# A change to a kernel

A Trainium2 kernel in raw Bass. Each change is traced through the code before it is run; then its result is given, and at the end why.

## The inputs

From the reference program:

~~~python
D_MODEL = 1024
BATCH = 1
SEQ = 512
DEPTH = 4
CHUNK = 64
N_MIXERS = 3
RMS_EPS = 1e-6
ROPE_THETA = 500000.0
NEG_INF = -1e30
D_FF = 4 * D_MODEL
MLA_HEADS = 8
MLA_NOPE = 128
MLA_ROPE = 64
MLA_V = 128
MLA_Q_LORA = 384
MLA_KV_LORA = 256
Q_BLOCK = 128
LRU_WIDTH = D_MODEL
LRU_BLOCKS = 8
LRU_BLOCK = LRU_WIDTH // LRU_BLOCKS
CONV_WIDTH = 4
LRU_C = 8.0
SWA_Q_HEADS = 16
SWA_KV_HEADS = 4
SWA_HEAD_DIM = D_MODEL // SWA_Q_HEADS
SWA_ROT_DIM = SWA_HEAD_DIM // 4
SWA_WINDOW = 128
SWA_WIN_CHUNKS = SWA_WINDOW // CHUNK
N_MLA_LAYERS = (DEPTH + 2) // 3
N_LRU_LAYERS = (DEPTH + 1) // 3
N_SWA_LAYERS = DEPTH // 3
kernel_name = 'hybrid_mla_rglru_swa_chunk_causal'
~~~

The reference program's inputs, by name, type and shape:

~~~text
x: float32 [1, 512, 1024]
positions: int32 [1, 512]
norm_mix: float32 [4, 1024]
norm_mlp: float32 [4, 1024]
norm_final: float32 [1024]
mla_w_in: float32 [2, 1024, 704]
mla_q_norm: float32 [2, 384]
mla_kv_norm: float32 [2, 256]
mla_w_uq: float32 [2, 384, 1536]
mla_w_ukv: float32 [2, 256, 2048]
mla_w_o: float32 [2, 1024, 1024]
lru_w_in: float32 [1, 1024, 2048]
lru_conv_w: float32 [1, 4, 1024]
lru_conv_b: float32 [1, 1024]
lru_w_rgate: float32 [1, 8, 128, 128]
lru_b_rgate: float32 [1, 1024]
lru_w_igate: float32 [1, 8, 128, 128]
lru_b_igate: float32 [1, 1024]
lru_lambda: float32 [1, 1024]
lru_w_out: float32 [1, 1024, 1024]
swa_w_in: float32 [1, 1024, 1536]
swa_b_in: float32 [1, 1536]
swa_sinks: float32 [1, 16]
swa_w_o: float32 [1, 1024, 1024]
swa_b_o: float32 [1, 1024]
mlp_w1: float32 [4, 1024, 4096]
mlp_w2: float32 [4, 4096, 1024]
~~~

## The kernel

This version passes the check below. Parts that the changes do not touch are left out, as marked.

~~~python
from contextlib import ExitStack
import numpy as np
import concourse.bass as bass
from concourse import mybir
ALU = mybir.AluOpType
ACT = mybir.ActivationFunctionType
AX = mybir.AxisListType
F32 = mybir.dt.float32
F32R = mybir.dt.float32r
I32 = mybir.dt.int32
P = 128
D = 1024
T = 512
KC = D // P
# ... lines 15 to 36 left out
PAIR = 2 * T
# ... lines 38 to 40 left out
BLOCK = 2 * T
# ... lines 42 to 80 left out
def turn_parts():
# ... lines 82 to 84 left out
    for bits in (14, 26, 38, 50):
        unit = 1 << (200 - bits)
        part = (left + unit // 2) // unit
        parts.append(part / (1 << bits))
# ... lines 89 to 94 left out
class Operand:
    def __init__(self, role, raw, others=(), made=None):
        self.role, self.raw, self.others, self.made = role, raw, others, made
def weight_plan():
    raws, ops, raw_starts = [], [], []
    sums = 0
    phase = 0
    def plain(u):
        raw = Raw(u, phase)
        raws.append(raw)
        ops.append(Operand("tail" if u[0] == "mla_in_tail" else "plain", raw))
        raw.freed = len(ops)
# ... lines 107 to 110 left out
    def seven(i, at):
        nonlocal sums
        a, q, e, b = (Raw(("w1_block", i, half, at + n, BLOCK), phase, True)
                      for half, n in ((0, 0), (0, HALF), (1, HALF), (1, 0)))
        raws.extend((a, q, e, b))
        ops.append(Operand("A11", a, (q,)))
# ... lines 117 to 125 stand in the diff
        sums += 4
    def mlp(i):
        for s in range(SLICES):
            for g in range(2):
                if s == g == 0:
# ... lines 131 to 156 left out
    for phase, (kind, i) in enumerate(PHASES):
        raw_starts.append(len(raws))
        {"mla": lambda: mla(i), "lru": lru, "swa": swa, "mlp": lambda: mlp(i), "final": lambda: None}[kind]()
    raw_starts.append(len(raws))
# ... lines 161 to 164 left out
        raw.after = free_at[raw.slot]
# ... lines 166 to 168 left out
    return raws, ops, raw_starts
EXTRA = 2
# ... lines 171 to 176 left out
    def add(self, name, k=1):
        self.n[name] = self.n.get(name, 0) + k
    def now(self, name):
        return self.n.get(name, 0)
def need(eng, sem, value):
    if not isinstance(value, int) or value > 0:
        eng.wait_ge(sem, value)
def trunk(nc, A):
    raws, ops, raw_starts = weight_plan()
    with ExitStack() as ctx:
# ... lines 187 to 190 left out
        psum = ctx.enter_context(nc.psum_tensor("psum", [P, 4 * PAIR], F32))
# ... lines 192 to 195 left out
        u_hi = sb("u_hi", [P, KC * T], F32R)
        with nc.sbuf_tensor("u_lo_f32", [P, KC * T], F32) as u_lo_f32:
            pass
        u_lo = sb("u_lo", [P, KC * T], F32R)
# ... lines 200 to 223 left out
        def chunk(t, k, n=1):
            return t[:, k * T:(k + n) * T]
# ... lines 226 to 232 left out
        mlp_m = cut(("turned", 6 * BLOCK), ("relu", 2 * PAIR), ("tables", 1792 + T), ("raw", EXTRA * BLOCK))
        assert 8 * BLOCK + T + 1792 + EXTRA * BLOCK <= ARENA
        c11, c21, c12, c22 = (chunk(mlp_m["relu"], n) for n in range(4))
        first_tokens, other_tokens = chunk(mlp_m["relu"], 0, 2), chunk(mlp_m["relu"], 2, 2)
# ... lines 237 to 240 left out
        T4 = H12
        def block_chunk(t, k):
            half = t[:, k // 4 * 2 * BLOCK:(k // 4 + 1) * 2 * BLOCK]
            return half.rearrange("p (j k t) -> p k j t", j=2, k=4)[:, k % 4]
        first_half, other_half = u_hi_f32[:, 2 * BLOCK:4 * BLOCK], u_lo_f32[:, 2 * BLOCK:4 * BLOCK]
        def of_tokens(half, j):
            return half.rearrange("p (k j t) -> p j k t", j=2, t=HALF)[:, j]
# ... lines 248 to 253 stand in the diff
            if raw.slot < SLOTS:
                return w_raw[:, raw.slot * UNIT:raw.slot * UNIT + raw.unit[-1]]
            at = raw.slot - SLOTS
            return mlp_m["raw"][:, at * BLOCK:(at + 1) * BLOCK]
# ... lines 258 to 294 left out
        def area(a):
            return psum[:, a * PAIR:(a + 1) * PAIR]
        def bank(a, b=0):
            return psum[:, a * PAIR + b * T:a * PAIR + (b + 1) * T]
# ... lines 299 to 314 left out
        turned_made = sem("turned_made")
        turned_hi_done = sem("turned_hi_done")
        turned_ready = sem("turned_ready")
        c_copied = sem("c_copied")
        c_added = sem("c_added")
# ... lines 320 to 322 left out
        psum_done = sem("psum_done")
        area_free = [sem(f"area_free{a}") for a in range(5)]
# ... lines 325 to 330 left out
        root_done = sem("root_done")
# ... lines 332 to 341 left out
        u_ready = sem("u_ready")
        x_ready = sem("x_ready")
# ... lines 344 to 352 left out
        vec_step = sem("vec_step")
# ... lines 354 to 397 left out
        UHI = [chunk(u_hi, k) for k in range(KC)]
        ULO = [chunk(u_lo, k) for k in range(KC)]
# ... lines 400 to 412 left out
        jobs = {"adds": 0}
# ... lines 414 to 420 left out
        def _(sp):
# ... lines 422 to 444 left out
            def load():
                raw = raws[c.now("raw")]
                u, landed = raw.unit, w_loaded[raw.slot]
                need(sp, w_ready, raw.after)
# ... lines 449 to 457 left out
                elif u[0] == "mla_uq":
# ... lines 459 to 505 left out
        def _(pe):
            c = Counts()
            def claim(a):
                need(pe, area_free[a], c.now(f"area{a}"))
# ... lines 510 to 581 left out
            def norm_sums(a, spare=0):
                def run():
                    if spare:
                        need(pe, area_free[a], c.now(f"area{a}"))
# ... lines 586 to 588 left out
                    c.add("sums")
                    pe.wait_ge(sums_hi_done, c.now("sums"))
                    nc.tensor.matmul(to, ones_r[:, :], ssq_hi[:, :], start=True, stop=False)
                    pe.wait_ge(sums_lo_done, c.now("sums"))
# ... lines 593 to 630 left out
            def units_of_u(kp):
                pe.wait_ge(u_ready, c.now("u_ready") + (2 if kp < 2 else 4))
            def down(g):
                square_group((0, 1) if g == 0 else (2, 3), UHI, ULO, units_of_u if g == 0 else anything)
                if g == 1:
                    c.add("u_ready", 4)
            def seven_products(g, layer):
                xy, own = (0, 1) if g == 0 else (2, 3)
                r = c.now("rounds")
                c.add("rounds")
                def group(to, tokens, begun):
                    next_unit_ready()
                    wh, wl = unit()
                    for m in range(2):
                        for k in range(4):
                            at = slice(k * HALF + m * P, k * HALF + (m + 1) * P)
                            kt = slice(k * HALF, (k + 1) * HALF)
                            mm = product(to[:, m * HALF:(m + 1) * HALF], (wh[:, at], wl[:, at]),
                                         (tokens[0][:, kt], tokens[1][:, kt]), not begun and m == k == 0,
                                         m == 1 and k == 3, skip=True)
                    mm.then_inc(unit_done, 1)
                    c.add("tensor_unit")
                claim(xy)
                group(bank(xy, 0), H11, False)
                claim(own)
                jobs["round", r] = c.now(f"area{xy}"), c.now(f"area{own}")
                pe.wait_ge(turned_ready, 4 * layer + 2)
                group(bank(own, 0), T3, False)
                pe.wait_ge(c_copied, 3 * r + 1)
                pe.wait_ge(turned_ready, 4 * layer + 3)
                group(bank(xy, 0), T2, True)
                group(bank(xy, 1), H21, False)
                pe.wait_ge(c_copied, 3 * r + 2)
                group(bank(xy, 0), T1, True)
                pe.wait_ge(c_copied, 3 * r + 3)
                pe.wait_ge(turned_ready, 4 * layer + 4)
                group(bank(own, 0), T4, True)
                pe.wait_ge(c_added, 2 * r + 2)
                group(bank(xy, 0), H22, True)
            def mlp(layer, last):
                square_group((0, 1), BLOCK_HI, BLOCK_LO, h_chunks, {3: norm_sums(3, 1)}, blocks=True)
                c.add("h", 8)
                for s in range(SLICES):
                    if s:
                        seven_products(0, layer)
                    seven_products(1, layer)
# ... lines 677 to 686 left out
            def turn_x(b):
# ... lines 688 to 690 left out
                if b == 0:
                    pe.wait_ge(x_ready, 4 * (SLICES * sum(k == "mlp" for k, _ in PHASES) - 1))
# ... lines 693 to 695 left out
            def down_by_rows():
                claim(0)
                for kp in range(4):
# ... lines 699 to 701 left out
                    elif kp == 3:
# ... lines 703 to 731 left out
                c.add("u_ready", 4)
                jobs["last u"] = c.now("u_ready")
# ... lines 734 to 736 left out
            def mla(j):
# ... lines 738 to 740 left out
                for kq in range(2):
                    next_unit_ready()
                    wh, wl = (w.rearrange("p (a n) -> p a n", n=256) for w in unit())
                    for kk in range(4):
                        k = 4 * kq + kk
                        if k == KC - 1 and j == 0:
                            rotary_angles(0, 2)()
                            jobs["mla", j, "tables area"] = c.now("area2")
# ... lines 749 to 790 left out
                def latent_sums():
                    claim(3)
                    jobs["mla", j, "sums area"] = c.now("area3")
# ... lines 794 to 800 left out
                    summed("sums")
# ... lines 802 to 835 left out
                def scores(i):
# ... lines 837 to 867 left out
                    jobs["mla", j, "scores areas", i] = c.now("area2"), c.now("area3")
# ... lines 869 to 890 left out
                def weighted(i):
                    pe.wait_ge(area_free[2], c.now("area2"))
# ... lines 893 to 976 left out
                jobs["mla", j, "before out"] |= {name: c.now(name) for name in ("psum_done", "area2", "area3", "area4")}
# ... lines 978 to 980 left out
            def lru():
# ... lines 982 to 985 left out
                jobs["xb", 3], jobs["xb", 2] = c.now("area3"), c.now("area2")
# ... lines 987 to 994 left out
                def gates_and_input(g):
# ... lines 996 to 1001 left out
                    jobs["gate", g] = c.now("area2"), c.now("area3")
# ... lines 1003 to 1006 left out
                for g, kp in LRU_OUT:
                    pe.wait_ge(u_ready, c.now("u_ready") + kp + 1)
# ... lines 1009 to 1023 left out
                c.add("u_ready", 4)
            def swa():
# ... lines 1026 to 1085 left out
                def transposes(i):
# ... lines 1087 to 1096 left out
                    jobs["swa", "turned area", i] = c.now("area2")
                def weighted(i):
                    pe.wait_ge(area_free[2], jobs["swa", "turned area", i])
# ... lines 1100 to 1166 left out
                jobs["swa", "before out"] |= {name: c.now(name) for name in ("psum_done", "area2", "area3", "area4")}
# ... lines 1168 to 1174 left out
            for n, (kind, i) in enumerate(PHASES):
                if kind == "mla":
                    mla(i)
                elif kind == "mlp":
                    mlp(i, last=n + 2 == len(PHASES))
                elif kind == "lru":
                    lru()
                elif kind == "swa":
                    swa()
                passed.append(dict(c.n))
        @block.vector
        def _(dve):
            c = Counts()
            def link(ins):
                ins.then_inc(vec_step, 1)
                c.add("vec_step")
                dve.wait_ge(vec_step, c.now("vec_step"))
            def free(ins, a):
                ins.then_inc(area_free[a], 1)
                c.add(f"area{a}")
            def exact(t):
                return t.bitcast(F32)
            def split(n):
                for _ in range(n):
                    if c.now("unit") == len(ops):
                        return
                    op = ops[c.now("unit")]
                    tile = raw_tile(op.raw)
                    at = c.now("unit") % SLOTS * UNIT
                    to = slice(at, at + op.raw.unit[-1])
                    dve.wait_ge(w_hi_done, c.now("unit") + 1)
                    if op.role == "tail":
                        raw, high, low = (w.rearrange("p (a n) -> p a n", a=4) for w in (tile, w_hi[:, to], w_lo[:, to]))
                        nc.vector.tensor_tensor(low[:, :, 0:P], raw[:, :, 0:P], exact(high[:, :, 0:P]), ALU.subtract)
                        ropes = slice(P, P + ROPE)
                        ins = nc.vector.tensor_tensor(high[:, :, P + ROPE:], raw[:, :, ropes],
                                                      exact(high[:, :, ropes]), ALU.subtract)
                    else:
                        ins = nc.vector.tensor_tensor(w_lo[:, to], tile, exact(w_hi[:, to]), ALU.subtract)
                    ins.then_inc(w_ready, 1)
                    c.add("unit")
                    if op.role == "A11":
                        a21, = op.others
                        dve.wait_ge(w_loaded[a21.slot], a21.landed)
                        nc.vector.tensor_tensor(tile, tile, raw_tile(a21), ALU.add).then_inc(sums_made, 1)
                    elif op.role == "A11+A21":
                        a22, _ = op.others
                        dve.wait_ge(w_loaded[a22.slot], a22.landed)
                        nc.vector.tensor_tensor(tile, tile, raw_tile(a22), ALU.add).then_inc(sums_made, 1)
                    elif op.role == "A11+A21+A22":
# ... lines 1225 to 1231 stand in the diff
                c.add("psum_done")
                dve.wait_ge(psum_done, c.now("psum_done"))
            def units_passed(n):
                c.add("tensor_unit", n)
                dve.wait_ge(unit_done, c.now("tensor_unit"))
            def prepare(p, gain, blocks=False):
                for k in (2 * p, 2 * p + 1):
# ... lines 1239 to 1243 left out
                    nc.vector.scalar_tensor_tensor(out=low, in0=rows, scalar=col(*gain(k)),
                                                   in1=exact(high), op0=ALU.mult, op1=ALU.subtract
# ... lines 1246 to 1251 left out
            def root_ready():
                c.add("root")
                dve.wait_ge(root_done, c.now("root"))
            def sums_lo():
                c.add("sums")
                dve.wait_ge(sums_hi_done, c.now("sums"))
                nc.vector.tensor_tensor(ssq_lo, ssq[:, :], exact(ssq_hi), ALU.subtract).then_inc(sums_lo_done, 1)
            def norm_rows():
                sum_ready()
                root_ready()
                free(nc.vector.tensor_scalar(var[:, :], bank(2), 1.0 / D, EPS, ALU.mult, ALU.add), 2)
                link(nc.vector.reciprocal(root[:, :], root[:, :]))
                newton(rstd[:, :], root[:, :], var[:, :], rstd2[:, :])
            def norm_var():
# ... lines 1266 to 1272 stand in the diff
            def by_tokens(to, row):
                dve.wait_ge(const_loaded, 32)
                blocks = var[:, :].rearrange("p (b n) -> p b n", b=QB)
                link(nc.vector.tensor_tensor(blocks, row[:, :].rearrange("p (b n) -> p b n", b=QB),
                                             ident.unsqueeze(1).to_broadcast([P, QB, P]), ALU.mult))
# ... lines 1278 to 1282 left out
            def diagonal(to, t, ready):
                nc.vector.tensor_tensor(to[:, :].rearrange("p (b n) -> p b n", b=QB),
                                        ident.unsqueeze(1).to_broadcast([P, QB, P]),
                                        exact(t).unsqueeze(2).to_broadcast([P, QB, P]), ALU.mult).then_inc(ready, 1)
            def norm_columns(out, a, n, inner=False, scale=1.0, spread=True):
                sum_ready()
                if inner:
                    free(nc.vector.scalar_tensor_tensor(out=var4, in0=bank(a)[:, 0:QB], scalar=1.0 / n, in1=rstd2_4,
                                                        op0=ALU.mult, op1=ALU.mult), a)
                else:
                    free(nc.vector.tensor_scalar(var4, bank(a)[:, 0:QB], 1.0 / n, None, ALU.mult), a)
                dve.wait_ge(area_free[a], c.now(f"area{a}"))
                nc.vector.tensor_scalar(var4, var4, EPS, None, ALU.add).then_inc(var_ready, 1)
                root_ready()
# ... lines 1297 to 1304 left out
                link(nc.vector.tensor_tensor(scales_lo, out, exact(scales_hi), ALU.subtract))
                diagonal(diag_lo, scales_lo, diag_lo_ready)
                if not inner:
                    link(nc.vector.tensor_tensor(rstd2_4, rstd4, rstd4, ALU.mult))
            def spread_in(to, a=2):
                sum_ready()
                free(nc.vector.tensor_copy(to, bank(a)), a)
                dve.wait_ge(area_free[a], c.now(f"area{a}"))
# ... lines 1313 to 1325 stand in the diff
                    if q == 0:
                        sum_ready()
                    else:
                        units_passed(4)
                    free(nc.vector.tensor_tensor(two(other_tokens), two(area(a)), twice(rstd2[:, :]), ALU.mult), a)
                    dve.wait_ge(area_free[a], c.now(f"area{a}"))
                    nc.vector.tensor_tensor(chunk(x, 2 * a, 2), chunk(x, 2 * a, 2), other_tokens, ALU.add
                                            ).then_inc(x_ready, 1)
                    dve.wait_ge(x_ready, jobs["adds"] + 1)
                    jobs["adds"] += 1
            def add_rows(g, b):
                if g == 1:
                    dve.wait_ge(last_bank, b + 1)
                elif b == 0:
                    sum_ready()
                elif b == 2:
# ... lines 1342 to 1347 left out
            def rows_down():
# ... lines 1349 to 1356 left out
                dve.wait_ge(x_ready, 4 * (SLICES * sum(k == "mlp" for k, _ in PHASES) - 1))
                dve.wait_ge(u_ready, jobs["last u"])
# ... lines 1359 to 1367 left out
            def turned_lo(to, source):
                c.add("turned_hi")
                dve.wait_ge(turned_hi_done, c.now("turned_hi"))
                nc.vector.tensor_tensor(by_chunk(to[1]), source, exact(by_chunk(to[0])), ALU.subtract
                                        ).then_inc(turned_ready, 1)
            def product_passed():
                c.add("tensor_unit")
                dve.wait_ge(unit_done, c.now("tensor_unit"))
            def u_lo_of(g, j):
                c.add("u_hi")
                dve.wait_ge(u_hi_done, c.now("u_hi"))
                block = (first_tokens, other_tokens)[j]
                nc.vector.tensor_tensor(tokens_of(u_lo, g, j), by_chunk(block), exact(tokens_of(u_hi, g, j)),
                                        ALU.subtract).then_inc(u_ready, 1)
            def seven_products(g):
                xy, own = (0, 1) if g == 0 else (2, 3)
                r = c.now("rounds")
# ... lines 1385 to 1396 stand in the diff
                dve.wait_ge(c_copied, 3 * r + 1)
                nc.vector.tensor_tensor(c11, bank(xy, 1), c11, ALU.add).then_inc(c_added, 1)
                split(1)
                product_passed()
                dve.wait_ge(c_copied, 3 * r + 3)
                nc.vector.tensor_tensor(c22, c22, bank(xy, 0), ALU.subtract).then_inc(c_added, 1)
                split(1)
                product_passed()
                free(nc.vector.tensor_tensor(c21, bank(own, 0), c21, ALU.subtract), own)
                split(1)
                u_lo_of(g, 0)
# ... lines 1408 to 1413 stand in the diff
                nc.vector.tensor_tensor(b11, b11, b12, ALU.subtract).then_inc(turned_made, 1)
                sums_lo()
                c.add("gained", 4)
                dve.wait_ge(gained_done, c.now("gained"))
                nc.vector.tensor_tensor(b12, b12, b22, ALU.subtract).then_inc(turned_made, 1)
                split(1)
                turned_lo(T1, b11)
                turned_lo(T3, b12)
                nc.vector.scalar_tensor_tensor(out=b11, in0=b11, scalar=-1.0, in1=b22, op0=ALU.mult,
                                               op1=ALU.subtract).then_inc(turned_made, 1)
# ... lines 1424 to 1441 stand in the diff
                    if s + 1 == SLICES:
                        break
                    split(4)
                    add_scaled(0)
                    split(4)
# ... lines 1447 to 1456 left out
            def add_product(gain, bias=None, units=(4, 4)):
                for g in range(2):
                    for q in range(2):
# ... lines 1460 to 1464 left out
                        if bias is None:
                            free(nc.vector.tensor_tensor(chunk(x, 2 * a, 2), chunk(x, 2 * a, 2), area(a), ALU.add), a)
                        else:
# ... lines 1468 to 1472 left out
                            free(add, a)
# ... lines 1474 to 1476 left out
            def rotate(rows, swapped, a, scratch, wide=False):
                f = two if wide else (lambda t: t)
                tab = (lambda t: twice(t[:, :])) if wide else (lambda t: t[:, :])
                free(nc.vector.tensor_tensor(f(scratch), f(swapped), tab(sin), ALU.mult), a)
# ... lines 1481 to 1488 left out
            def head_lo(o_hi, o_lo):
# ... lines 1490 to 1492 left out
                free(nc.vector.tensor_tensor(o_lo, bank(3, 1), exact(o_hi), ALU.subtract), 4)
            def mla(j, gain):
# ... lines 1495 to 1505 left out
                def lo(t, a, b):
                    g = col("q_norm", 3 * j + t) if t < 3 else col("kv_norm", 2 * j + t - 3)
                    c.add("u_hi")
                    dve.wait_ge(u_hi_done, c.now("u_hi"))
                    return nc.vector.scalar_tensor_tensor(out=ULO[t], in0=bank(a, b), scalar=g, in1=exact(UHI[t]),
                                                          op0=ALU.mult, op1=ALU.subtract)
                c.add("psum_done")
                c.add("tensor_unit", 4)
                for t in range(4):
                    ins = lo(t, t // 2, t % 2)
                    if t % 2:
                        free(ins, t // 2)
# ... lines 1518 to 1523 left out
                free(nc.vector.tensor_tensor(k_raw, bank(3, 1), rope, ALU.add), 3)
# ... lines 1525 to 1530 left out
                def query_lo(n):
# ... lines 1532 to 1534 left out
                    nc.vector.tensor_tensor(chunk(q_lo, at, 2), area(0), exact(chunk(q_hi, at, 2)), ALU.subtract
# ... lines 1536 to 1545 left out
                def key_rope_lo():
                    c.add("rope_hi")
                    dve.wait_ge(rope_hi_done, c.now("rope_hi"))
                    nc.vector.tensor_tensor(ROPE_KLO, k_raw, exact(ROPE_KHI), ALU.subtract)
                def latent_scales():
                    done("sums")
# ... lines 1552 to 1555 left out
                    dve.wait_ge(area_free[3], jobs["mla", j, "sums area"])
                    nc.vector.tensor_scalar(var8, var8, EPS, None, ALU.add).then_inc(var_ready, 1)
                    root_ready()
# ... lines 1559 to 1562 left out
                    nc.vector.tensor_tensor(scales_lo, token_scale, exact(scales_hi), ALU.subtract
# ... lines 1564 to 1575 left out
                def query_rope_lo(n):
# ... lines 1577 to 1580 left out
                    nc.vector.tensor_tensor(ROPE_Q[s][down, :], q_raw[up, :], exact(ROPE_Q[s][up, :]), ALU.subtract)
                    nc.vector.tensor_tensor(ROPE_Q[s + 1][up, :], q_raw[down, :], exact(ROPE_Q[s + 1][down, :]),
                                            ALU.subtract).then_inc(ropes_ready, 1)
# ... lines 1584 to 1587 left out
                def key_lo(n):
# ... lines 1589 to 1591 left out
                    nc.vector.tensor_tensor(chunk(h_lo, at, 2), k_wide, exact(chunk(h_hi, at, 2)), ALU.subtract
# ... lines 1593 to 1694 left out
            def lru(gain):
# ... lines 1696 to 1703 left out
                def fill_pads(g):
                    for k in range(4 * g, 4 * g + 4):
                        if k == 0:
                            sum_ready()
                        elif k == 2:
                            units_passed(4)
                        elif k == 4:
                            dve.wait_ge(xc_done, 4)
                            sum_ready()
                        elif k == 6:
                            units_passed(4)
                        a = (0, 1, 3, 2)[k // 2]
                        ins = nc.vector.tensor_tensor(pads[k % 4][:, 3:], bank(a, k % 2), rstd[:, :], ALU.mult)
                        if k % 2:
                            free(ins, a)
                    dve.wait_ge(area_free[a], c.now(f"area{a}"))
                def conv(k):
                    pad, out = pads[k % 4], chunk(m["xc"], k)
                    dve.wait_ge(tap_done, k + 1)
                    for w in range(1, 4):
                        ins = nc.vector.scalar_tensor_tensor(out=out, in0=pad[:, w:w + T], scalar=col("conv_w", 8 * w + k),
# ... lines 1725 to 1728 left out
                def gate_in(g, q):
# ... lines 1730 to 1733 left out
                    free(nc.vector.tensor_tensor(two(gate[2 * g + q]), two(area(2 + q)),
                                                 twice(rstd[:, :]), ALU.mult), 2 + q)
                def decay(k):
                    r, i, t = rit[k % 4]
                    dve.wait_ge(decay_in, k + 1)
                    ins = nc.vector.scalar_tensor_tensor(out=r, in0=r, scalar=1.0, in1=t, op0=ALU.add, op1=ALU.mult)
# ... lines 1740 to 1761 left out
                def y_lo(p):
                    c.add("u_hi")
                    dve.wait_ge(u_hi_done, c.now("u_hi"))
                    nc.vector.tensor_tensor(chunk(u_lo, 2 * p, 2), gate[p],
                                            exact(chunk(u_hi, 2 * p, 2)), ALU.subtract).then_inc(u_ready, 1)
# ... lines 1767 to 1815 left out
            def swa(gain):
# ... lines 1817 to 1845 left out
                free(nc.vector.tensor_tensor(two(kraw), two(area(0)), twice(rstd[:, :]), ALU.mult), 0)
                dve.wait_ge(extra_loaded, 32)
                for t in range(QB):
                    ins = nc.vector.scalar_tensor_tensor(out=m["v"][:, t * 256:(t + 1) * 256],
# ... lines 1850 to 1852 left out
                free(ins, 1)
# ... lines 1854 to 1913 left out
            def final():
                for b in range(QB):
# ... lines 1916 to 1921 left out
                    root_ready()
# ... lines 1923 to 1932 left out
            def first_lo(k):
# ... lines 1934 to 1936 left out
                nc.vector.scalar_tensor_tensor(out=LO[k], in0=chunk(x, k), scalar=col(*gains(-1)(k)),
                                               in1=exact(HI[k]), op0=ALU.mult, op1=ALU.subtract).then_inc(h_ready, 1)
# ... lines 1939 to 1950 left out
            nc.vector.tensor_tensor(w_lo[:, 0:T], w_raw[:, 0:T], exact(w_hi[:, 0:T]), ALU.subtract
# ... lines 1952 to 1954 left out
            nc.vector.tensor_tensor(w_lo[:, T:PAIR], w_raw[:, T:PAIR], exact(w_hi[:, T:PAIR]), ALU.subtract
# ... lines 1956 to 1962 left out
            for n, (kind, i) in enumerate(PHASES):
# ... lines 1964 to 1967 left out
                for name in ("psum_done", "tensor_unit", "area0", "area1", "area2", "area3", "area4"):
                    assert c.now(name) == passed[n].get(name, 0), (kind, i, name, c.now(name), passed[n])
        @block.scalar
        def _(act):
# ... lines 1972 to 1977 left out
            nc.scalar.activation(ones_r[:, :], ones[:, :], ACT.Copy).then_inc(ones_rounded, 1)
            act.wait_ge(cols_loaded, 16)
            def link(ins):
                ins.then_inc(act_step, 1)
                c.add("act_step")
                act.wait_ge(act_step, c.now("act_step"))
            def split(n):
                for _ in range(n):
                    if c.now("unit") == len(ops):
                        return
                    op = ops[c.now("unit")]
                    at = c.now("unit") % SLOTS * UNIT
                    to = slice(at, at + op.raw.unit[-1])
                    if op.made is None:
                        act.wait_ge(w_loaded[op.raw.slot], op.raw.landed)
                    else:
                        act.wait_ge(sums_made, op.made)
                    need(act, unit_done, c.now("unit") + 1 - SLOTS)
                    nc.scalar.activation(w_hi[:, to], raw_tile(op.raw), ACT.Copy).then_inc(w_hi_done, 1)
                    c.add("unit")
# ... lines 1998 to 2003 left out
            def gained(k, gain, blocks=False):
                to, rows = (BLOCK_HI[k], two(chunk(x, k))) if blocks else (HI[k], chunk(x, k))
                nc.scalar.activation(to, rows, ACT.Copy, scale=col(*gain(k))).then_inc(h_hi_done, 1)
# ... lines 2007 to 2026 left out
            def sums_hi():
                act.wait_ge(squares_added, c.now("squares_added"))
                nc.scalar.activation(ssq_hi, ssq[:, :], ACT.Copy).then_inc(sums_hi_done, 1)
            def norm_root(sums=bank(2)):
                sum_ready()
                nc.scalar.activation(root[:, :], sums, ACT.Sqrt, bias=eps_col, scale=1.0 / D).then_inc(root_done, 1)
# ... lines 2033 to 2036 left out
                nc.scalar.activation(root4, var4, ACT.Sqrt).then_inc(root_done, 1)
            def spread_passed():
                c.add("psum_done")
            def relu_of(q):
                if q == 0:
# ... lines 2042 to 2052 stand in the diff
                c.add("tensor_unit", 4)
                c.add("x_ready", 2)
            def rows_down():
                def x_rows(b):
                    act.wait_ge(x_turned, b + 1)
                    nc.scalar.activation(rows[b], area(2 + b % 2), ACT.Copy).then_inc(area_free[2 + b % 2], 1)
# ... lines 2059 to 2074 left out
            def turned_hi(to, source):
                c.add("turned")
                act.wait_ge(turned_made, c.now("turned"))
                nc.scalar.activation(by_chunk(to[0]), source, ACT.Copy).then_inc(turned_hi_done, 1)
            def product_passed():
                c.add("tensor_unit")
                act.wait_ge(unit_done, c.now("tensor_unit"))
            def u_hi_of(g, j):
                block = (first_tokens, other_tokens)[j]
                link(nc.scalar.activation(block, block, ACT.Square))
                nc.scalar.activation(tokens_of(u_hi, g, j), by_chunk(block), ACT.Copy).then_inc(u_hi_done, 1)
            def seven_products(g):
                xy, own = (0, 1) if g == 0 else (2, 3)
                r = c.now("rounds")
                c.add("rounds")
                product_passed()
# ... lines 2091 to 2103 stand in the diff
                product_passed()
                nc.scalar.activation(c21, bank(xy, 0), ACT.Copy).then_inc(c_copied, 1)
                act.wait_ge(u_ready, c.now("u_ready"))
                need(act, x_ready, c.now("x_ready"))
                nc.scalar.activation(c22, bank(own, 0), ACT.Copy).then_inc(c_copied, 1)
                split(1)
                c.add("tensor_unit", 3)
                split(2)
                act.wait_ge(c_added, 2 * r + 2)
                link(nc.scalar.activation(c22, c22, ACT.Relu))
                split(1)
                act.wait_ge(area_free[own], jobs["round", r][1])
                link(nc.scalar.activation(first_tokens, first_tokens, ACT.Relu))
                u_hi_of(g, 0)
                product_passed()
# ... lines 2119 to 2124 stand in the diff
                    half = first_half if k < 4 else other_half
                    nc.scalar.activation(chunk(half, k % 4), chunk(x, k), ACT.Copy, scale=col(*gains(n)(k))
                                         ).then_inc(gained_done, 1)
            def mlp(n, gain):
                if PHASES[n - 1][0] != "mla":
# ... lines 2130 to 2135 left out
                split(1)
                turned_hi(T1, b11)
                turned_hi(T3, b12)
                split(1)
                turned_hi(T2, b11)
# ... lines 2141 to 2152 stand in the diff
                    split(4)
                    down_passed()
                    split(4)
                    down_passed()
                if not gain:
# ... lines 2158 to 2160 left out
                for g in range(2):
                    down_passed()
                    def ready(p):
                        act.wait_ge(x_ready, c.now("x_ready") - 1 + p % 2)
# ... lines 2165 to 2191 left out
            def head_hi(o_hi):
                sum_ready()
                nc.scalar.activation(o_hi, bank(3, 1), ACT.Copy).then_inc(o_hi_done, 1)
            def mla(n, j, gain):
                if j:
                    sums_hi()
                    split(2)
                    norm_root()
# ... lines 2200 to 2206 left out
                for t in range(5):
# ... lines 2208 to 2217 left out
                    nc.scalar.activation(UHI[t], source, ACT.Copy, scale=g).then_inc(u_hi_done, 1)
                nc.scalar.activation(mla_m["rope"][0:ROPE, :], bank(3, 1)[ROPE:P, :], ACT.Copy)
                nc.scalar.activation(mla_m["rope"][ROPE:P, :], bank(3, 1)[0:ROPE, :], ACT.Copy).then_inc(rows_turned, 1)
# ... lines 2221 to 2225 left out
                def query_hi(n):
                    done("nope", n)
                    nc.scalar.activation(chunk(q_hi, 2 * (n % 2), 2), area(0), ACT.Copy).then_inc(q_hi_done, 1)
                def query_raw(n):
                    done("rope", n)
                    need(act, ropes_ready, PAIRS * j + n)
                    nc.scalar.activation(q_raw, bank(1), ACT.Copy).then_inc(area_free[1], 1)
# ... lines 2233 to 2235 left out
                def key_scales():
                    done("scales")
                    nc.scalar.activation(mla_m["rkv"], bank(3), ACT.Copy).then_inc(area_free[3], 1)
                def key_rope_hi():
                    rope_ready()
                    nc.scalar.activation(ROPE_KHI, k_raw, ACT.Copy).then_inc(rope_hi_done, 1)
                def query_rope_hi(n):
# ... lines 2243 to 2245 left out
                    nc.scalar.activation(ROPE_Q[s][up, :], q_raw[up, :], ACT.Copy)
                    nc.scalar.activation(ROPE_Q[s + 1][down, :], q_raw[down, :], ACT.Copy).then_inc(rope_hi_done, 1)
                def key_hi(n):
                    act.wait_ge(area_free[0], jobs["mla", j, "keys area", n])
                    nc.scalar.activation(chunk(h_hi, 2 * (n % 2), 2), k_wide, ACT.Copy).then_inc(k_hi_done, 1)
# ... lines 2251 to 2254 left out
                def values(n, a=1):
                    done("values", n)
                    for t in range(QB):
                        at = t * T + n % 2 * 256
                        ins = nc.scalar.activation(mla_m["v"][:, at:at + 256], area(a)[:, t * 256:(t + 1) * 256],
                                                   ACT.Copy, scale=token_scale[:, t:t + 1])
# ... lines 2261 to 2274 left out
                def turned(i):
                    done("transposes", i, 3)
                    nc.scalar.activation(mla_m["pt"][:, 896:ATT], area(3)[:, 0:384], ACT.Copy).then_inc(area_free[3], 1)
                    done("transposes", i, 2)
                    nc.scalar.activation(mla_m["pt"][:, 0:896], area(2)[:, 0:896], ACT.Copy).then_inc(area_free[2], 1)
                def out_hi(i):
                    done("weighted", i)
                    nc.scalar.activation(OHI[i], bank(3, 1), ACT.Copy).then_inc(o_hi_done, 1)
# ... lines 2283 to 2288 left out
                for b in range(QB):
                    ins = nc.scalar.activation(diag_lo[:, b * P:(b + 1) * P], ident, ACT.Copy,
# ... lines 2291 to 2301 left out
                turned(0)
# ... lines 2303 to 2309 left out
                turned(1)
# ... lines 2311 to 2314 left out
                turned(2)
# ... lines 2316 to 2322 left out
                turned(3)
# ... lines 2324 to 2327 left out
                turned(4)
# ... lines 2329 to 2334 left out
                turned(5)
# ... lines 2336 to 2339 left out
                turned(6)
# ... lines 2341 to 2344 left out
                turned(7)
# ... lines 2346 to 2352 left out
            def lru(n, gain):
# ... lines 2354 to 2359 left out
                norm_root()
# ... lines 2361 to 2401 left out
                def y_hi(p):
                    act.wait_ge(y_done, p + 1)
                    nc.scalar.activation(chunk(u_hi, 2 * p, 2), gate[p], ACT.Copy
# ... lines 2405 to 2453 left out
                c.add("u_ready", 4)
                split(4)
                after_mixer(n, gain)
            def swa(n, gain):
# ... lines 2458 to 2460 left out
                norm_root()
# ... lines 2462 to 2489 left out
                def out_hi(i):
                    done("weighted", i)
                    nc.scalar.activation(UHI[i], bank(3, 1), ACT.Copy).then_inc(o_hi_done, 1)
# ... lines 2493 to 2499 left out
                nc.scalar.activation(m["v_back"][CHUNK:P, :], m["v"][0:CHUNK, :], ACT.Copy)
                query_bias(0)
                nc.scalar.activation(m["v_back"][0:CHUNK, 256:], m["v"][CHUNK:P, 0:3 * 256], ACT.Copy)
                query_bias(1)
                act.wait_ge(k_rotated, 1)
                for g in range(SW_G):
                    ins = nc.scalar.activation(chunk(m["kd"], g)[64:P, :],
                                               chunk(m["p"], g // 2)[64 * (g % 2):64 * (g % 2) + 64, :], ACT.Copy)
                ins.then_inc(k_copied, 1)
                query_bias(2)
                for i in range(KC):
# ... lines 2511 to 2514 left out
                    for half in range(2):
                        done("transposes", i, half)
                        ins = nc.scalar.activation(m["pt"][:, half * T:(half + 1) * T], bank(2, half), ACT.Copy)
# ... lines 2518 to 2531 left out
            nc.scalar.activation(w_hi[:, T:PAIR], w_raw[:, T:PAIR], ACT.Copy).then_inc(w_hi_done, 1)
# ... lines 2533 to 2541 left out
            for n, (kind, i) in enumerate(PHASES):
                if kind == "final":
                    for b in range(QB):
# ... lines 2545 to 2551 left out
                        nc.scalar.activation(to, to, ACT.Copy, scale=rstd4[:, b:b + 1]).then_inc(out_act, 1)
# ... lines 2553 to 2555 left out
                for name in ("psum_done", "tensor_unit"):
                    assert c.now(name) == passed[n].get(name, 0), (kind, i, name, c.now(name), passed[n])
        @block.gpsimd
        def _(pool):
            c = Counts()
            g = nc.gpsimd
            def link(ins):
                ins.then_inc(pool_step, 1)
                c.add("step")
                pool.wait_ge(pool_step, c.now("step"))
# ... lines 2566 to 2579 left out
            def angles(kind, first=False):
# ... lines 2581 to 2584 left out
                def whole_off(t):
                    link(g.tensor_scalar(n, t, 1.0, ROUND, ALU.mult, ALU.add))
                    link(g.tensor_scalar(n, n, 1.0, -ROUND, ALU.mult, ALU.add))
                    link(g.tensor_tensor(t, t, n, ALU.subtract))
# ... lines 2589 to 2596 left out
                link(g.tensor_tensor(rest, head, ang, ALU.subtract))
                link(g.tensor_tensor(head, head, rest, ALU.subtract))
                link(g.tensor_tensor(rest, ang, head, ALU.subtract))
# ... lines 2600 to 2701 left out
~~~

## The check

Each version is built for the chip and then run in the instruction-level simulator with its race detector on. The run must end, and the outputs must be finite and agree with the reference within bounds. A version can fail by a data race, a semaphore race, a deadlock, NaN or inf, wrong values, a read of memory that it has not written, or a refusal by the build. The simulator fills memory that was never written with NaN and refuses most reads of bytes that still belong to an earlier tile.

## Change 1, to the kernel above

~~~diff
--- before.py
+++ after.py
@@ -117,9 +117,9 @@
         ops.append(Operand("A11+A21", a, (e, q), made=sums + 1))
         ops.append(Operand("A11+A21+A22", a, (e, q), made=sums + 2))
         ops.append(Operand("A12", b))
-        ops.append(Operand("A21+A22", q, (b, a), made=sums + 3))
+        ops.append(Operand("A21+A22", q, made=sums + 3))
         q.freed = len(ops)
-        ops.append(Operand("A22", e))
+        ops.append(Operand("A22", e, (b, a)))
         e.freed = len(ops)
         ops.append(Operand("A11+A12+A21+A22", b, made=sums + 4))
         a.freed = b.freed = len(ops)
@@ -248,6 +248,7 @@
         b11, b12, b21, b22 = (of_tokens(half, j) for half in (first_half, other_half) for j in range(2))
         def by_chunk(t):
             return t.rearrange("p (k t) -> p k t", t=HALF)
+        first_squares_at = by_chunk(first_tokens), b12
         def tokens_of(t, g, j):
             return of_tokens(t[:, g * 2 * BLOCK:(g + 1) * 2 * BLOCK], j)
         def raw_tile(raw):
@@ -1225,7 +1226,7 @@
                         a22, a21 = op.others
                         nc.vector.tensor_tensor(raw_tile(a21), raw_tile(a21), raw_tile(a22), ALU.add
                                                 ).then_inc(sums_made, 1)
-                    elif op.role == "A21+A22":
+                    elif op.role == "A22":
                         b, a = op.others
                         nc.vector.tensor_tensor(raw_tile(b), raw_tile(b), raw_tile(a), ALU.add).then_inc(sums_made, 1)
             def sum_ready():
@@ -1266,7 +1267,6 @@
                 sum_ready()
                 link(nc.vector.tensor_scalar(var[:, :], bank(3, 1), 1.0 / D, EPS, ALU.mult, ALU.add))
             def norm_scale():
-                root_ready()
                 link(nc.vector.reciprocal(root[:, :], root[:, :]))
                 newton(rstd[:, :], root[:, :], var[:, :], rstd2[:, :])
                 link(nc.vector.tensor_tensor(rstd2[:, :], rstd[:, :], rstd[:, :], ALU.mult))
@@ -1313,13 +1313,13 @@
             def squares_of(q):
                 c.add(f"area{q}")
                 dve.wait_ge(area_free[q], c.now(f"area{q}"))
-                r = chunk(mlp_m["relu"], 2 * q, 2)
+                r = first_squares_at[q]
                 nc.vector.tensor_tensor(r, r, r, ALU.mult).then_inc(squared, 1)
             def low_of_squares(q):
                 c.add("u_hi")
                 dve.wait_ge(u_hi_done, c.now("u_hi"))
-                nc.vector.tensor_tensor(chunk(u_lo, 2 * q, 2), chunk(mlp_m["relu"], 2 * q, 2),
-                                        exact(chunk(u_hi, 2 * q, 2)), ALU.subtract).then_inc(u_ready, 1)
+                nc.vector.tensor_tensor(by_chunk(chunk(u_lo, 2 * q, 2)), first_squares_at[q],
+                                        exact(by_chunk(chunk(u_hi, 2 * q, 2))), ALU.subtract).then_inc(u_ready, 1)
             def add_scaled(g):
                 for q in range(2):
                     a = 2 * g + q
@@ -1385,12 +1385,8 @@
                 c.add("rounds")
                 c.add("tensor_unit", 3)
                 split(1)
-                if r % 7 == 0:
-                    nc.vector.tensor_tensor(b21, b21, b11, ALU.add).then_inc(turned_made, 1)
-                split(1)
-                if r % 7 == 0:
-                    turned_lo(T4, b21)
-                elif g == 1:
+                split(1)
+                if g == 1:
                     u_lo_of(0, 1)
                 split(1)
                 product_passed()
@@ -1408,6 +1404,33 @@
                 c.add("tensor_unit")
                 split(1)
                 c.add(f"area{xy}")
+            def first_round(r):
+                c.add("rounds")
+                c.add("tensor_unit", 3)
+                split(2)
+                nc.vector.tensor_tensor(b21, b21, b11, ALU.add).then_inc(turned_made, 1)
+                split(1)
+                turned_lo(T4, b21)
+                product_passed()
+                dve.wait_ge(c_copied, 3 * r + 1)
+                nc.vector.tensor_tensor(c11, bank(2, 1), c11, ALU.add).then_inc(c_added, 1)
+                split(1)
+                product_passed()
+                dve.wait_ge(c_copied, 3 * r + 3)
+                nc.vector.tensor_tensor(c22, c22, bank(2, 0), ALU.subtract).then_inc(c_added, 1)
+                norm_var()
+                root_ready()
+                c.add("psum_done")
+                product_passed()
+                free(nc.vector.tensor_tensor(c21, bank(3, 0), c21, ALU.subtract), 3)
+                squares_of(1)
+                split(1)
+                low_of_squares(1)
+                split(1)
+                u_lo_of(1, 0)
+                c.add("tensor_unit")
+                split(1)
+                c.add("area2")
             def mlp(gain):
                 c.add("gained", 4)
                 dve.wait_ge(gained_done, c.now("gained"))
@@ -1424,18 +1447,15 @@
                 split(1)
                 turned_lo(T2, b11)
                 squares_of(0)
-                norm_var()
+                split(1)
                 low_of_squares(0)
-                split(1)
-                squares_of(1)
-                split(1)
-                low_of_squares(1)
-                c.add("psum_done")
                 c.add("tensor_unit", 4)
                 for s in range(SLICES):
                     if s:
                         seven_products(0)
-                    seven_products(1)
+                        seven_products(1)
+                    else:
+                        first_round(c.now("rounds"))
                     u_lo_of(1, 1)
                     if s == 0:
                         norm_scale()
@@ -2042,11 +2062,11 @@
                     act.wait_ge(psum_done, c.now("psum_done") + 2)
                 else:
                     units_passed(4)
-                nc.scalar.activation(chunk(mlp_m["relu"], 2 * q, 2), area(q), ACT.Relu).then_inc(area_free[q], 1)
+                nc.scalar.activation(first_squares_at[q], by_chunk(area(q)), ACT.Relu).then_inc(area_free[q], 1)
             def high_of_squares(q):
                 c.add("squared")
                 act.wait_ge(squared, c.now("squared"))
-                nc.scalar.activation(chunk(u_hi, 2 * q, 2), chunk(mlp_m["relu"], 2 * q, 2), ACT.Copy
+                nc.scalar.activation(by_chunk(chunk(u_hi, 2 * q, 2)), first_squares_at[q], ACT.Copy
                                      ).then_inc(u_hi_done, 1)
             def down_passed():
                 c.add("psum_done")
@@ -2091,13 +2111,7 @@
                 act.wait_ge(u_ready, c.now("u_ready") - 1)
                 nc.scalar.activation(c11, bank(xy, 0), ACT.Copy).then_inc(c_copied, 1)
                 split(1)
-                if r % 7 == 0:
-                    norm_root(bank(3, 1))
-                    c.add("psum_done")
-                    high_of_squares(1)
-                    split(1)
-                    turned_hi(T4, b21)
-                elif g == 1:
+                if g == 1:
                     u_hi_of(0, 1)
                 split(1)
                 product_passed()
@@ -2119,6 +2133,37 @@
                 nc.scalar.activation(c12, bank(xy, 0), ACT.Relu).then_inc(area_free[xy], 1)
                 split(1)
                 act.wait_ge(area_free[xy], jobs["round", r][0])
+                c.add("u_ready", 2)
+            def first_round(r):
+                c.add("rounds")
+                product_passed()
+                act.wait_ge(u_ready, c.now("u_ready") - 1)
+                nc.scalar.activation(c11, bank(2, 0), ACT.Copy).then_inc(c_copied, 1)
+                split(2)
+                product_passed()
+                product_passed()
+                nc.scalar.activation(c21, bank(2, 0), ACT.Copy).then_inc(c_copied, 1)
+                split(1)
+                turned_hi(T4, b21)
+                need(act, x_ready, c.now("x_ready"))
+                nc.scalar.activation(c22, bank(3, 0), ACT.Copy).then_inc(c_copied, 1)
+                c.add("tensor_unit", 3)
+                split(1)
+                norm_root(bank(3, 1))
+                c.add("psum_done")
+                act.wait_ge(c_added, 2 * r + 2)
+                link(nc.scalar.activation(c22, c22, ACT.Relu))
+                split(1)
+                high_of_squares(1)
+                act.wait_ge(area_free[3], jobs["round", r][1])
+                split(1)
+                link(nc.scalar.activation(first_tokens, first_tokens, ACT.Relu))
+                act.wait_ge(u_ready, c.now("u_ready"))
+                u_hi_of(1, 0)
+                product_passed()
+                nc.scalar.activation(c12, bank(2, 0), ACT.Relu).then_inc(area_free[2], 1)
+                split(1)
+                act.wait_ge(area_free[2], jobs["round", r][0])
                 c.add("u_ready", 2)
             def half_gained(n, ks):
                 for k in ks:
@@ -2141,12 +2186,15 @@
                 relu_of(0)
                 split(1)
                 high_of_squares(0)
+                act.wait_ge(turned_ready, 4 * (c.now("turned") // 4) + 2)
                 relu_of(1)
                 c.add("u_ready", 2)
                 for s in range(SLICES):
                     if s:
                         seven_products(0)
-                    seven_products(1)
+                        seven_products(1)
+                    else:
+                        first_round(c.now("rounds"))
                     u_hi_of(1, 1)
                     if s + 1 == SLICES:
                         break
~~~

### Trace

1. The hunks in order.
- Weight plan: the fourth in-place sum (b += a) moves from op "A21+A22" to op "A22", and the DVE branch moves with it.
- `first_squares_at`: squares of q=1 move from relu chunks 2 and 3 to `b12`.
- `norm_scale` loses `root_ready()`.
- `squares_of`, `low_of_squares`, `relu_of` and `high_of_squares` use the new views.
- DVE and ACT `seven_products` lose their `r % 7 == 0` arms, and a separate `first_round` appears on both engines with xy=2, own=3.
- DVE `mlp` drops `norm_var`, `squares_of(1)` and `low_of_squares(1)` from before the loop. ACT `mlp` gains a wait on `turned_ready`.

2. Weight sums. DVE now makes sum 1 at A11, 2 at A11+A21, 3 at A11+A21+A22 and 4 at A22. The consumers have `made` = sums+1, +2, +3, +4. Op "A11+A12+A21+A22" is index 6, and A22 is index 5. Could b be changed before its plain high and low parts are taken? A12 is op 3 and DVE passes it two ops earlier, having waited for `w_hi_done`. `a.freed = b.freed` comes after op 6. ACT split of op 6 now waits for DVE's op 5, which needs only ACT's op 5. No cycle arises there.

3. Shapes. `b12` is [P, 4, 256] with row step 512 inside u_hi columns 2048..4095. `by_chunk(area(1))` is [P, 4, 256]. The copy to `chunk(u_hi, 2, 2)` lands in columns 1024..2047, disjoint from b12, and the element order survives both rearrangements. The PSUM operand is a single fp32 input. All are legal.

4. Is b12 still being read when `relu_of(1)` writes it? Its last readers are `turned_hi(T3, b12)` on ACT and `turned_lo(T3, b12)` on DVE. DVE raises `turned_ready` for T1 (1), T3 (2), T2 (3), T4 (4). ACT's counter "turned" is 4·layer+3 at the new wait, so it waits for 4·layer+2. That is T3's low part, and it closes the question.

5. Who overwrites b12 next? `u_hi_of(1, 1)` writes `tokens_of(u_hi, 1, 1)`, the same bytes. Inside `first_round` ACT first does `act.wait_ge(u_ready, c.now("u_ready"))`, the base plus 2, which includes `low_of_squares(1)`. Its own `high_of_squares(1)` is covered by the same chain, since DVE waited for `u_hi_done`. `u_hi_of(1, 0)` writes b11, whose last reader is DVE's `b21 + b11`; ACT's `turned_hi(T4)` waited for that `turned_made`. `u_lo_of(1, 0)` writes b21 after `turned_lo(T4, b21)` on DVE, whose read is covered by DVE's wait for the product with T4, since PE waits for T4's `turned_ready` before that product; and ACT's read of b21 preceded the `turned_hi_done` that it awaited. Ordered.

6. c11, c21 and c22. c11 waits for u_ready base+1, so the squares of q=0 in chunks 0 and 1 are consumed. c22 is in chunk 3, which squares of q=1 no longer use, so only `x_ready` is needed, and that wait stays. The in-place ReLU of `first_tokens` follows `area_free[3]`, raised with c21 after c11 was added. These hold.

7. Products are P1 H11, P2 T3, P3 T2, P4 H21, P5 T1, P6 T4, P7 H22. P3 needs `c_copied` 3r+1, P5 3r+2, P6 3r+3 and T4, P7 `c_added` 2r+2. ACT's c21 copy follows P3, T4's high part needs DVE's b21, which precedes any product wait on DVE, and c22 follows. DVE's wait for P4 comes after `turned_lo(T4)`. `high_of_squares(1)` waits for `squared`, issued after P6; P6 depends on nothing later in ACT. The order of dependencies has no cycle if the weight units are ready.

8. Unit readiness. Before the change DVE calls split 4 times for the group of 4 units ahead of the rounds, then 7 for the round: 11 for 11 units. ACT's printed splits also give 3+8=11. After it, DVE has 3+7 (2+1+1+1+1+1) and ACT 3+7, so each has one call fewer per MLP phase. In `first_round` DVE waits for P6, unit index 9, after 7 calls, so a lead of 3 is needed on entry. Over several MLP phases the lead may shrink to nothing. SLOTS, the initial lead and the mixers' splits are in lines left out. This is a possible starvation later in the run, not proved by the printed lines.

9. The norm. Old order: DVE did `norm_var()`, whose `link` waits for completion, then `low_of_squares(0)` raised u_ready to base+1. ACT waited for that before c11 and only later ran `norm_root(bank(3, 1))`. The two reads of PSUM bank (3, 1) were therefore ordered.

10. New order. DVE: wait `c_copied` 3r+3, subtract into c22 with `c_added`, then `norm_var()`, reading `bank(3, 1)`, and only then `root_ready()`. ACT: the c22 copy raises 3r+3, then `split(1)`, then `norm_root(bank(3, 1))`. Its only waits between are `w_loaded` or `sums_made`, `unit_done`, and `psum_done` for the sum. Does any of these follow norm_var? The `act.wait_ge(c_added, 2 * r + 2)` stands after norm_root, and c_added itself precedes norm_var. `root_ready` stands after norm_var. So neither read waits for the other.

11. Do two reads matter? The Trainium skill's PSUM page states that ScalarE and VectorE on the same bank and quadrant collide even when both read, with wrong data. Both reads span all 128 partitions of bank (3, 1). Timing does not part them either: after 3r+3 DVE has one 512-wide subtraction and ACT one 1024-wide copy before the respective reads, of comparable length. `norm_rows` by contrast puts `root_ready()` ahead of its read of bank(2).

12. Does the moved `root_ready` leave another hole? Area 3 is freed by c21 after root_ready, so the next writer of bank (3, 1) is held behind both reads. `norm_scale` reads root after the same wait. Both are sound.

13. Weighing. The square buffers, sums and T4 path hold. Met first is the unordered pair of reads of PSUM bank (3, 1) by VectorE and ScalarE in the first MLP's first round. The lost split per MLP is a second risk, a hang in a later phase. The forecast is a PSUM bank conflict, with some doubt whether the detector reports two reads.

Verdict before the run: it fails with a data race (chance of passing: 33 in 100).

### Result

The version failed with a data race.

~~~text
PsumBankConflict: PSUM bank conflict (core 0): DVE READ(psum) and the earlier Activation READ(psum) both use PSUM bank 7, partitions 0-31, and nothing orders them: the earlier instruction is Activation instruction #205 and engine DVE is only synchronized with Activation instructions through #204.
Prior Instruction I-17217 : ACT Activation wait:S[psum_done]>=57 out=[dt.float32@root_set:[[512, 128], [1, 512]]] in=[dt.float32@psum_set+3584:[[4096, 128], [1, 512]], dt.float32@small_set+96:[[152, 128], [1, 1]], 0.0009765625, 0] func=ActivationFunctionType.Sqrt  update:S[root_done]++1
Current Instruction I-14054 : DVE TensorScalarPtr wait:S[psum_done]>=57 out=[dt.float32@var_set:[[512, 128], [1, 512]]] in=[dt.float32@psum_set+3584:[[4096, 128], [1, 512]], 0.0009765625, 0.000001] op0=AluOpType.mult reverse0=False op1=AluOpType.add reverse1=False apply_transpose=False is_tensor_scalar_addr=False is_scalar_tensor_tensor=False is_tensor_tensor_scan=False negate_second_output=False  update:S[vec_step]++1
~~~

## Trying a fix

Step 10: VectorE's `norm_var` read and Activation #205 (`norm_root`) share bank 7; synchronization reaches only #204, because `root_ready()` follows `norm_var()`. It must precede it. Step 8's slip, ten `split` calls for eleven units, is mended too, before the norm on both engines.

~~~diff
--- before.py
+++ after.py
@@ -1419,6 +1419,7 @@
                 dve.wait_ge(c_copied, 3 * r + 3)
                 nc.vector.tensor_tensor(c22, c22, bank(2, 0), ALU.subtract).then_inc(c_added, 1)
+                split(1)
+                root_ready()
                 norm_var()
-                root_ready()
                 c.add("psum_done")
                 product_passed()
@@ -2149,5 +2150,5 @@
                 nc.scalar.activation(c22, bank(3, 0), ACT.Copy).then_inc(c_copied, 1)
                 c.add("tensor_unit", 3)
-                split(1)
+                split(2)
                 norm_root(bank(3, 1))
                 c.add("psum_done")
~~~

VectorE waits for `root_done` before it reads bank (3, 1), and `norm_root` waits for nothing that VectorE does after that wait. Each engine makes eight splits by then, no more than the old order allowed before `c_added`, and eleven by the end of the round. The sixth product now needs a lead of two units. The slot count and loads are in left-out lines, and a second unordered pair may have been hidden, so some doubt remains. Chance of passing: 77 in 100.

The patched version passed the check.

The run confirms that root_done now orders the two reads; it was simulated, not run on a chip. The patch cures the fault: norm_var now reads the bank only after the square root has finished. The added splits restore eleven on each engine, but no run tested them alone, so neither their need nor a starvation without them is proven.

## Why change 1 failed

The deciding rule is in the message, and the Trainium skill's PSUM page agrees: ScalarE and VectorE collide on one bank and quadrant even when both read. The wait on psum_done orders each reader after the producer, not the readers among themselves. Before the change, the chain of step 9 protected them. A chip would be harmed whenever the two reads overlap in time; this was not run.

The trace in hindsight. The forecast was right. Steps 9 and 10 and the rule in step 11 decided it. The timing sentence in step 11 does not hold. The message says that DVE is synchronized through Activation #204, which by the printed lines is the weight copy just before norm_root. DVE's seventh split waits for that copy, and DVE then makes its own 1024-wide subtraction and the c22 subtraction before norm_var. The Activation read can therefore start well before the DVE read, so nothing printed shows that the two would overlap on a chip. They are unordered all the same, since no wait keeps them apart. The result settles the doubt in step 13 about "whether the detector reports two reads": it does.

The counts of step 8 hold on a recount: 4 + 7 = 11 splits on DVE and 3 + 8 = 11 on ACT before, 3 + 7 = 10 on each after, with a lead of 3 needed at the sixth product. The patched version adds one split on each engine ahead of the norm, which restores 11 and lowers that lead to 2. Whether the missing split alone would starve a later phase was not run, and it rests on left-out lines, as the step says.

To carry over. When a read of a PSUM bank is moved on VectorE or ScalarE, look for the wait that orders it against the other engine's read of the same bank and quadrant; a shared wait on the producer does not order two readers.
